# A change to a kernel

A Trainium2 kernel in raw Bass. Each change is traced through the code before it is run; then its result is given, and at the end why.

## The inputs

From the reference program:

~~~python
D_MODEL = 1024
BATCH = 1
SEQ = 1024
DEPTH = 1
D_MIX = D_MODEL
D_ATT = D_MIX // 2
D_CONV = D_MIX - D_ATT
HEAD_DIM = 64
N_HEADS = D_ATT // HEAD_DIM
N_IDX_HEADS = 4
IDX_DIM = 64
TOPK_MAX = 256
CONV_WIDTH = 31
Q_BLOCK = 128
EPS = 1e-6
NEG = -1e30
IN_WIDTHS = (D_ATT, HEAD_DIM, HEAD_DIM, D_ATT, N_IDX_HEADS * IDX_DIM, IDX_DIM, N_IDX_HEADS, 2 * D_CONV, D_CONV)
D_IN = sum(IN_WIDTHS)
SPLIT_POINTS = tuple(int(p) for p in np.cumsum(IN_WIDTHS)[:-1])
kernel_name = "hybrid_dsa_conformer_conv_block"
_drawn_inputs = setup_inputs
def setup_inputs(seed: int = 0) -> dict:
    key = jax.random.key(seed)
    ks = jax.random.split(key, 16)
    nrm = jax.random.normal
    f32 = jnp.float32
    return {
        "x": nrm(ks[0], (BATCH, SEQ, D_MODEL), f32),
        "c": nrm(ks[1], (BATCH, D_MODEL), f32),
        "w_ada": nrm(ks[2], (DEPTH, D_MODEL, 3 * D_MODEL), f32) * (0.5 * D_MODEL ** -0.5),
        "b_ada": nrm(ks[3], (DEPTH, 3 * D_MODEL), f32) * 0.02,
        "g_pre": 1.0 + 0.1 * nrm(ks[4], (DEPTH, D_MODEL), f32),
        "w_in": nrm(ks[5], (DEPTH, D_MODEL, D_IN), f32) * (D_MODEL ** -0.5),
        "w_dw": nrm(ks[6], (DEPTH, CONV_WIDTH, D_CONV), f32) * (CONV_WIDTH ** -0.5),
        "b_dw": nrm(ks[7], (DEPTH, D_CONV), f32) * 0.02,
        "g_cnorm": 1.0 + 0.1 * nrm(ks[8], (DEPTH, D_CONV), f32),
        "b_cnorm": nrm(ks[9], (DEPTH, D_CONV), f32) * 0.02,
        "w_pw2": nrm(ks[10], (DEPTH, D_CONV, D_CONV), f32) * (D_CONV ** -0.5),
        "b_pw2": nrm(ks[11], (DEPTH, D_CONV), f32) * 0.02,
        "w_out": nrm(ks[12], (DEPTH, D_MIX, D_MODEL), f32) * (D_MIX ** -0.5),
        "g_post": 1.0 + 0.1 * nrm(ks[13], (DEPTH, D_MODEL), f32),
    }
def setup_inputs(seed=0):
    import zlib
    import numpy as np
    out = dict(_drawn_inputs(seed))
    spreads = {}
    factors = {'b_dw': 7.373, 'b_cnorm': 8.0, 'b_pw2': 7.541}
    for name, (base, spread) in spreads.items():
        noise = np.random.default_rng([zlib.crc32(name.encode()), seed]).standard_normal(out[name].shape)
        drawn = base * np.exp(spread * noise) if base else spread * noise
        out[name] = __import__('jax').numpy.asarray(drawn.astype(out[name].dtype))
    for name, factor in factors.items():
        out[name] = (out[name] * factor).astype(out[name].dtype)
    return out
~~~

## The kernel

This version passes the check below. Parts that the changes do not touch are left out, as marked.

~~~python
from contextlib import ExitStack
import concourse.bass as bass
from concourse import mybir
ALU = mybir.AluOpType
ACT = mybir.ActivationFunctionType
F32 = mybir.dt.float32
F32R = mybir.dt.float32r
F16 = mybir.dt.float16
BF16 = mybir.dt.bfloat16
I32 = mybir.dt.int32
P = 128
T = 1024
D = 1024
TT = T // P
KC = D // P
HALF = 512
HD = 64
NH = 8
# ... lines 19 to 22 left out
CC = 4
# ... lines 24 to 26 left out
CHUNKS = ["KI", "QI0", "QI1", "G0", "A0", "G1", "A1", "KV", "Q0", "Q1", "G2", "A2", "Q2",
          "Q3", "G3", "A3", "GA0", "GA1", "GA2", "GA3", "GC1", "GC2", "GC3", "GC0"]
AT = {name: n for n, name in enumerate(CHUNKS)}
NCH = len(CHUNKS)
def bank_plan():
    out, n = [], 0
    while n < NCH:
        if CHUNKS[n][0] == "G" and CHUNKS[n][1].isdigit():
            out += [(n, 0), (n + 1, 0), (n, 1), (n + 1, 1)]
            n += 2
        elif n == 0:
            out += [(0, 0), (1, 0), (0, 1), (1, 1)]
            n += 2
        else:
            out += [(n, 0), (n, 1)]
            n += 1
# ... lines 43 to 50 stand in the diff
GROUPS = [(2, 3, 7), (4, 5, 6)]
ORDER = [i for g in GROUPS for i in g]
COL = {i: n for n, i in enumerate(ORDER)}
ROUNDS = 32
def keys(i):
    return (i + 1) * P
def off(i):
    return P * i * (i + 1) // 2
NSMALL = 192
XW = off(TT)
# ... lines 61 to 72 left out
def hybrid_block(nc, x, cols, consts, masks, dist, w_ada, w_in, w_pw2, w_out, out):
    with ExitStack() as ctx:
        nc_base = 16512
        top = 229344
        def at(name, kb, shape, dt=F32):
# ... lines 78 to 83 left out
        K = 1024
# ... lines 85 to 100 left out
        qs = at("qs", oH + 32 * K, [P, NH, T], F32R)
# ... lines 102 to 104 left out
        w_raw = at("w_raw", oW, [P, 2, KC, P])
        w_hi = at("w_hi", oW + 8 * K, [P, 2, KC, P], F32R)
# ... lines 107 to 112 left out
        q_raw = at("q_raw", oQ, [P, CC, T])
# ... lines 114 to 136 left out
        v = at("v", oV, [P, TT, HD])
# ... lines 138 to 153 left out
        q_lo = at("q_lo", oQ, [P, CC, T], F32R)
# ... lines 155 to 178 left out
        def sem(name):
            return ctx.enter_context(nc.semaphore(name))
# ... lines 181 to 183 left out
        s_w = [sem(f"w_loaded_{i}") for i in range(2)]
# ... lines 185 to 194 left out
        s_rx = sem("x_rstd_done")
        s_xn = sem("x_normed")
        s_pool = sem("pool_chain")
        s_dve = sem("dve_chain")
        s_mod = sem("ada_half_multiplied")
        s_part = sem("ada_half_weighted")
        s_row = sem("mod_rows_done")
        s_g1 = sem("mod_ready")
        s_xt = sem("x_transposed")
        s_h32 = sem("h32_ready")
# ... lines 205 to 210 stand in the diff
        s_kilo = sem("ki_lo_ready")
        s_thi = sem("t_hi_ready")
        s_tlo = sem("t_lo_ready")
        s_tanh = sem("tanh_ready")
        s_u = sem("u_half_ready")
        s_wit = sem("wi_transposed")
        s_wi = sem("wi_ready")
        s_idx = sem("index_logits_done")
        s_relu = sem("relu_done")
# ... lines 220 to 224 left out
        s_silu = sem("gate_silu_ready")
# ... lines 226 to 229 left out
        s_q = sem("q_raw_ready")
        s_y = sem("conv_done")
        s_mu = sem("mean_done")
        s_yc = sem("centred")
        s_sq = sem("square_done")
        s_var = sem("variance_done")
        s_std = sem("std_ready")
        s_yn = sem("normed")
        s_zt = sem("z_affine_tanh_ready")
        s_zs = sem("z_silu_ready")
        s_zhi = sem("z_hi_ready")
# ... lines 241 to 247 stand in the diff
        s_gb = sem("gate_broadcast")
        s_gate = sem("gate_rows_ready")
        s_wos = sem("wo_split")
        s_woh = sem("wo_hi_ready")
        s_sc = sem("scores_done")
        s_mx = sem("row_max_ready")
        s_exp = sem("probs_ready")
        s_pt = sem("probs_transposed")
        s_ptc = [sem("pt_copied_by_act"), sem("pt_copied_by_dve")]
# ... lines 257 to 269 left out
        def emptied(eng, b):
# ... lines 271 to 273 left out
            if b >= 2 * NCH:
                eng.wait_ge(s_yconv, b - 2 * NCH + 1)
# ... lines 276 to 284 left out
            elif kind[0] == "Q":
                eng.wait_ge(s_q, len(same))
# ... lines 287 to 334 left out
        def _(sp):
            def store(i):
                sp.wait_ge(s_of, i + 1)
                sp.dma_start(out[i * P:(i + 1) * P, :], xo[:, i % 2, :]).then_inc(s_out[i % 2], 16)
            sp.dma_start(cons[:], consts).then_inc(s_tables, 16)
            sp.dma_start(bits[:], masks).then_inc(s_tables, 16)
            sp.dma_start(colt[:], cols).then_inc(s_tables, 16)
            sp.dma_start(distance[:], dist).then_inc(s_tables, 16)
            def load_x(half):
                for i in range(4 * half, 4 * half + 4):
                    sp.dma_start(xin[:, i, :], x[i * P:(i + 1) * P, :]).then_inc(s_x[i], 16)
            def load_ada(b):
                if b >= 4:
                    sp.wait_ge(s_mod, b - 3)
                    sp.wait_ge(s_part, b - 3)
                sp.dma_start(ada[:, b % 4], w_ada[b]).then_inc(s_ada[b % 4], 16)
            def load_w(c):
                if c >= 2:
                    sp.wait_ge(s_split, c - 1)
                if c < NCH:
                    sp.dma_start(w_raw[:, c % 2], w_in[c]).then_inc(s_w[c % 2], 16)
                else:
                    sp.dma_start(w_raw[:, c % 2, 0:CC, :], w_pw2[c - NCH]).then_inc(s_w[c % 2], 16)
            def stack_qi(m):
                c, half, s = m // 2, m % 2, m % 2
                sl = slice(half * HALF, (half + 1) * HALF)
                sp.wait_ge(s_tlo, m + 1)
                for head, a in ((2 * c, 0), (2 * c + 1, HD)):
                    sp.dma_start(words(qi[0:HD, head, sl]), words(t_hi[a:a + HD, s, :])).then_inc(s_qst[s], 16)
                    sp.dma_start(words(qi[HD:P, head, sl]), words(t_lo[a:a + HD, s, :])).then_inc(s_qst[s], 16)
# ... lines 365 to 376 left out
            sp.wait_ge(s_kilo, 1)
            sp.dma_start(words(ki_hi[HD:P, :]), words(ki_hi[0:HD, :])).then_inc(s_dup, 16)
            sp.dma_start(words(ki_lo[HD:P, :]), words(ki_lo[0:HD, :])).then_inc(s_dup, 16)
            stack_qi(0)
            stack_qi(1)
            load_w(4)
            stack_qi(2)
            stack_qi(3)
            for c in range(5, 16):
                load_w(c)
            sp.wait_ge(s_klo, 1)
            sp.dma_start(words(k_hi[HD:P, :]), words(k_hi[0:HD, :])).then_inc(s_kdup, 16)
            sp.dma_start(words(k_lo[HD:P, :]), words(k_lo[0:HD, :])).then_inc(s_kdup, 16)
# ... lines 390 to 396 stand in the diff
            for c in range(KC):
                if c == CC:
                    sp.wait_ge(s_qs, 32 * CC)
                sp.dma_start(wo_raw[:, c, :], w_out[c * P:(c + 1) * P, :]).then_inc(s_wo[c], 16)
            sp.wait_ge(s_gb, 1)
            for i in range(TT):
                if i >= 2:
                    sp.wait_ge(s_out[i % 2], 16 * (i // 2))
                sp.dma_start(xo[:, i % 2, :], x[i * P:(i + 1) * P, :]).then_inc(s_xo[i % 2], 16)
# ... lines 406 to 408 left out
            for k in range(2):
                sp.wait_ge(s_out[k], 16 * (TT // 2))
        @block.tensor
        def _(pe):
# ... lines 413 to 420 left out
            def ada_rest(m):
                pe.wait_ge(s_part, 2 * (m + 1))
                nc.tensor.matmul(psum[:, ada_bank(m), :], con("mean"), part[:, m % 2, :], start=(m >= 4), stop=True)\
                    .then_inc(s_row, 1)
# ... lines 425 to 436 left out
            for m in range(4):
                ada_half(2 * m)
                ada_half(2 * m + 1)
                ada_rest(m)
# ... lines 441 to 445 left out
            def project(b):
                c, half = BANKS[b]
                sl = slice(half * HALF, (half + 1) * HALF)
                emptied(pe, b - 4)
                pe.wait_ge(s_split, c + 1)
                if b in (0, 2):
                    for p in range(2):
                        pe.wait_ge(s_hlo[p], CC * (half + 1))
                for k in range(KC):
                    for n, (w, h) in enumerate(((w_hi, h_hi), (w_hi, h_lo), (w_lo, h_hi))):
                        last = nc.tensor.matmul(psum[:, b % 4, :], w[:, c % 2, k, :], h[:, k, sl],
                                                start=(k == 0 and n == 0), stop=(k == KC - 1 and n == 2))
                last.then_inc(s_proj, 1)
            project(0)
            for t in range(KC, 12):
                turn_x(t)
# ... lines 462 to 478 stand in the diff
            for e, (i, j) in enumerate(IDX):
                if e == 0:
                    pe.wait_ge(s_wi, 1)
                if e >= 2:
                    pe.wait_ge(s_relu, e - 1)
                for a in range(0, keys(i), HALF):
                    z = min(a + HALF, keys(i))
                    for n, kk in enumerate((ki_hi, ki_lo)):
                        last = nc.tensor.matmul(psum[:, 4 + 2 * (e % 2) + a // HALF, 0:z - a],
# ... lines 488 to 495 stand in the diff
            pe.wait_ge(s_relu, len(IDX))
            for i in range(TT):
                last = nc.tensor.transpose(psum[:, 4 + i // 4, (i % 4) * P:(i % 4 + 1) * P],
                                           kv_raw[:, i * P:(i + 1) * P], ident)
            last.then_inc(s_vt, 1)
            def mean(c):
                pe.wait_ge(s_y, TAPS * (c + 1))
                if c == 0:
                    pe.wait_ge(s_v, 1)
# ... lines 505 to 507 left out
                    if c == CC - 1:
                        last.then_inc(s_mu, 1)
            def variance(half):
                for c in range(CC):
                    m = CC * half + c
                    pe.wait_ge(s_sq, m + 1)
                    nc.tensor.matmul(psum[:, 6 + half, :], con("mean"), sq[:, m % 2, :],
                                     start=(c == 0), stop=(c == CC - 1)).then_inc(s_var, 1)
            for b in range(18, 2 * NCH - 2):
                project(b)
# ... lines 518 to 527 stand in the diff
                    emptied(pe, b - 4)
                    pe.wait_ge(s_split, NCH + m + 1)
                    pe.wait_ge(s_zlo, CC * (half + 1))
                    for k in range(CC):
                        for n, (w, z) in enumerate(((w_hi, z_hi), (w_hi, z_lo), (w_lo, z_hi))):
                            last = nc.tensor.matmul(psum[:, b % 4, :], w[:, (NCH + m) % 2, k, :],
                                                    z[:, k, half * HALF:(half + 1) * HALF],
                                                    start=(k == 0 and n == 0), stop=(k == CC - 1 and n == 2))
                    last.then_inc(s_proj, 1)
            pe.wait_ge(s_qs, 32 * CC)
            pe.wait_ge(s_kdup, 32)
            pe.wait_ge(s_std, 2)
            def scores(n):
# ... lines 541 to 543 left out
                for a in range(0, keys(i), HALF):
                    z = min(a + HALF, keys(i))
                    for m, kk in enumerate((k_hi, k_lo)):
                        last = nc.tensor.matmul(psum[:, 4 + 2 * (n % 2) + a // HALF, 0:z - a],
                                                qs[:, h, i * P:(i + 1) * P], kk[:, a:z], start=(m == 0), stop=(m == 1))
                last.then_inc(s_sc, 1)
            def free_pt(use):
                q = PT_USES.index(use)
# ... lines 552 to 565 left out
            def values(n):
# ... lines 567 to 571 left out
                for blk in range(i + 1):
                    last = nc.tensor.matmul(psum[:, BANK_O, h * HD:(h + 1) * HD], pt[:, n % 2, blk * P:(blk + 1) * P],
# ... lines 574 to 625 left out
        def ring(a, n):
            return psum[:, a:a + 2, :].rearrange("p a b -> p (a b)")[:, 0:n]
        @block.scalar
        def _(act):
            act.wait_ge(s_tables, 64)
            nc.scalar.activation(c_th, col("c", 0, KC), ACT.Tanh, scale=0.5).then_inc(s_cth, 1)
            def x_squares(half):
                for i in range(4 * half, 4 * half + 4):
                    act.wait_ge(s_x[i], 16)
                    if i >= 1:
# ... lines 636 to 646 stand in the diff
                    act.wait_ge(s_hlo[t % 2], t // 2 - 1)
                nc.scalar.activation(h32[:, t % 4, :], psum[:, 4 * half + t % 4, :], ACT.Identity, bias=mod[:, k:k + 1],
                                     scale=g1[:, k:k + 1]).then_inc(s_h32, 1)
            def bank(b):
                c, half = BANKS[b]
                kind = CHUNKS[c]
                src = psum[:, b % 4, :]
                sl = slice(half * HALF, (half + 1) * HALF)
                if kind[0] == "A":
                    return
                act.wait_ge(s_proj, b + 1)
                if kind == "KI":
                    nc.scalar.copy(ki_raw[:, sl], src).then_inc(s_raw, 1)
                elif kind == "KV":
                    nc.scalar.copy(kv_raw[:, sl], src).then_inc(s_raw, 1)
                elif kind[:2] == "QI":
                    m = 2 * int(kind[2]) + half
                    if m >= 2:
                        act.wait_ge(s_qst[m % 2], 64)
                    nc.scalar.copy(t_hi[:, m % 2, :], src).then_inc(s_thi, 1)
                elif kind[0] == "Q":
                    j = int(kind[1])
                    nc.scalar.activation(q_raw[:, j, sl], src, ACT.Identity, scale=con("qscale", j, 1)).then_inc(s_q, 1)
                elif kind[:2] in ("GA", "GC"):
                    dst = (ga if kind[1] == "A" else gc)[:, int(kind[2]), sl]
                    if b - GATES >= 1:
                        act.wait_ge(s_silu, b - GATES)
                    if kind == "GC0" and half == 0:
                        act.wait_ge(s_cnt[0], ROUNDS)
                    if kind == "GC1" and half == 0:
                        act.wait_ge(s_klo, 1)
                        act.wait_ge(s_vt, 1)
                    nc.scalar.activation(dst, src, ACT.Copy, scale=0.5)
                    nc.scalar.activation(tg[:], src, ACT.Tanh, scale=0.5).then_inc(s_gat, 1)
                else:
                    m = 2 * int(kind[1]) + half
                    if m >= 1:
                        act.wait_ge(s_u, m)
# ... lines 685 to 694 stand in the diff
            for e, (i, j) in enumerate(IDX):
                act.wait_ge(s_idx, e + 1)
                if e >= 2:
# ... lines 698 to 705 stand in the diff
                    for i in GROUPS[g]:
                        o = off(i) - off(FIRST + 1)
                        dst = junk_2[:] if i == FIRST else junk[:, o:o + keys(i)]
                        last = nc.scalar.activation(dst, xs[:, off(i):off(i) + keys(i)], ACT.Sign,
                                                    bias=cand_f[:, COL[i]:COL[i] + 1], scale=-1.0,
                                                    accum_out=sums[:, COL[i]:COL[i] + 1])
                    last.then_inc(s_cnt[g], 1)
                    if g == 0 and EARLY + n < DURING:
                        bank(EARLY + n)
                if n == 7:
                    act.wait_ge(s_raw, 4)
                    nc.scalar.copy(k_hi[0:HD, :], kv_raw[0:HD, :]).then_inc(s_khi, 1)
# ... lines 718 to 724 stand in the diff
                for c in range(CC):
                    m = CC * half + c
                    act.wait_ge(s_yc, m + 1)
                    if m >= 2:
                        act.wait_ge(s_var, m - 1)
# ... lines 730 to 742 stand in the diff
                act.wait_ge(s_zs, m + 1)
                if m == 0:
                    act.wait_ge(s_proj, 2 * NCH)
                nc.scalar.copy(z_hi[:, c, sl], yc[:, c, sl]).then_inc(s_zhi, 1)
            for m in range(2 * CC):
                half, c = m // CC, m % CC
                sl = slice(half * HALF, (half + 1) * HALF)
                act.wait_ge(s_yn, m + 1)
                if m >= 2:
                    act.wait_ge(s_zs, m - 1)
# ... lines 753 to 767 stand in the diff
                        w = min(HALF, keys(HEADS[n][0]) - g * HALF)
                        act.wait_ge(s_pt, TURNED[n, g])
                        if n >= 2:
                            act.wait_ge(s_pv, n - 1)
                        nc.scalar.copy(pt[:, n % 2, g * HALF:g * HALF + w], psum[:, BANK_PT, 0:w]).then_inc(s_ptc[0], 1)
            def y_high(i, att):
                sl = slice(i * P, (i + 1) * P)
                if att:
                    act.wait_ge(s_ya, i + 1)
# ... lines 777 to 781 left out
                nc.scalar.copy(dst, src[:, :, sl]).then_inc(s_yhi[att], 1)
# ... lines 783 to 788 left out
            for step in range(STEPS):
# ... lines 790 to 797 left out
                if step < KC:
                    if step == 0:
                        act.wait_ge(s_proj, 2 * (NCH + CC))
                    act.wait_ge(s_wo[step], 16)
                    nc.scalar.copy(wo_hi[:, step, :], wo_raw[:, step, :]).then_inc(s_woh, 1)
                if step == GATE_STEP:
                    act.wait_ge(s_gb, 1)
                    act.wait_ge(s_bias, TT)
                    nc.scalar.copy(gate[:], ring(BANK_OUT, D)).then_inc(s_gate, 1)
# ... lines 807 to 817 left out
        def _(dve):
            link_n = [0]
            def link(ins):
                link_n[0] += 1
                ins.then_inc(s_dve, 1)
                dve.wait_ge(s_dve, link_n[0])
            nc.vector.memset(pw, -0.5)
            nc.vector.memset(u[:, :, 0:PAD], 0.0)
            link(nc.vector.memset(cand_f, 0.0))
            dve.wait_ge(s_tables, 64)
            for name in ("w_dw", "g_cn", "b_cn"):
                w = COLS[name][1]
                link(nc.vector.tensor_scalar(col(name, 0, w), col(name, 0, w), 0.5, None, ALU.mult))
            dve.wait_ge(s_cth, 1)
            link(nc.vector.scalar_tensor_tensor(out=c_act, in0=c_th, scalar=1.0, in1=col("c", 0, KC), op0=ALU.add,
                                                op1=ALU.mult))
            nc.vector.tensor_scalar(c_512, c_act, 256.0, None, ALU.mult)
            link(nc.vector.tensor_scalar(c_act, c_act, 0.5, None, ALU.mult))
            for k in range(KC):
                ins = nc.vector.tensor_scalar(c_rep[:, k, :], con("ident"), 0.0, c_act[:, k:k + 1], ALU.mult, ALU.add)
            ins.then_inc(s_cact, 1)
            def pick(m):
                dve.wait_ge(s_row, m + 1)
                a = CC * ADA[m]
                for j in range(CC):
                    ins = nc.vector.tensor_tensor_reduce(
                        out=picked[:, j, :], in0=psum[:, ada_bank(m), j * P:(j + 1) * P], in1=con("ident"), scale=1.0,
                        scalar=0.0, op0=ALU.mult, op1=ALU.add, accum_out=mod[:, a + j:a + j + 1])
                link(ins)
                link(nc.vector.tensor_tensor(mod[:, a:a + CC], mod[:, a:a + CC], col("b_ada", a, CC), ALU.add))
            def modulation(half):
# ... lines 849 to 851 left out
                nc.vector.scalar_tensor_tensor(out=g1[:, a:a + CC], in0=mod[:, KC + a:KC + a + CC], scalar=1.0,
                                               in1=col("g_pre", a, CC), op0=ALU.add, op1=ALU.mult).then_inc(s_g1, 1)
            def weigh(b):
# ... lines 855 to 858 left out
                for k in range(0 if m >= 4 else CC // 2, CC):
                    kk = CC * (b % 2) + k
                    dst, w = part[:, m % 2, :], c_512[:, kk:kk + 1]
                    if b % 2 == 0 and k in (0, CC // 2) and not (m >= 4 and k > 0):
                        ins = nc.vector.tensor_scalar(dst, ada[:, b % 4, k, :], w, None, ALU.mult)
                    else:
                        ins = nc.vector.scalar_tensor_tensor(out=dst, in0=ada[:, b % 4, k, :], scalar=w, in1=dst,
                                                             op0=ALU.mult, op1=ALU.add)
                    if k < CC - 1:
                        link(ins)
                ins.then_inc(s_part, 1)
                dve.wait_ge(s_part, b + 1)
            def norm_x(half):
                dve.wait_ge(s_rx, half + 1)
                for i in range(4 * half, 4 * half + 4):
                    nc.vector.tensor_scalar(xin[:, i, :], xin[:, i, :], rx[:, i:i + 1], None, ALU.mult)\
# ... lines 875 to 882 left out
            def h_parts(t):
# ... lines 884 to 886 left out
                if t % 2:
                    dve.wait_ge(s_hhi, t + 1)
                    nc.vector.tensor_tensor(h_lo[dst], h32[:, t % 4, :], h_hi[dst], ALU.subtract).then_inc(s_hlo[1], 1)
# ... lines 890 to 899 left out
            bank_1 = BANK_OF[AT["QI0"], 0]
            def bank(b):
                c, half = BANKS[b]
                kind = CHUNKS[c]
                if kind[:2] == "QI":
                    m = 2 * int(kind[2]) + half
                    dve.wait_ge(s_thi, m + 1)
                    nc.vector.tensor_tensor(t_lo[:, m % 2, :], psum[:, b % 4, :], t_hi[:, m % 2, :], ALU.subtract)\
                        .then_inc(s_tlo, 1)
                elif kind[0] == "A":
                    p = int(kind[1])
                    dve.wait_ge(s_proj, b + 1)
                    dve.wait_ge(s_tanh, 2 * p + half + 1)
                    nc.vector.scalar_tensor_tensor(
                        out=u[:, p % 2, PAD + half * HALF:PAD + (half + 1) * HALF], in0=th[:], scalar=1.0,
                        in1=psum[:, b % 4, :], op0=ALU.add, op1=ALU.mult).then_inc(s_u, 1)
            bank(bank_1)
            for b in range(8, 12):
# ... lines 918 to 924 stand in the diff
            gs = slice(2 * KC, 3 * KC)
            nc.vector.scalar_tensor_tensor(out=mod[:, gs], in0=mod[:, gs], scalar=float(HALF), in1=col("g_post", 0, KC),
                                           op0=ALU.mult, op1=ALU.mult).then_inc(s_g1, 1)
            dve.wait_ge(s_wi, 1)
            for e, (i, j) in enumerate(IDX):
                dve.wait_ge(s_relu, e + 1)
                dst = xs[:, off(i):off(i) + keys(i)]
                r, w = rl[:, e % 2, 0:keys(i)], wi[:, NI * i + j:NI * i + j + 1]
                if j == 0:
                    nc.vector.tensor_scalar(dst, r, w, None, ALU.mult).then_inc(s_acc, 1)
                else:
# ... lines 936 to 943 stand in the diff
                if k == 0:
                    dve.wait_ge(s_u, 2 * (c + 1))
                    ins = nc.vector.tensor_scalar(yc[:, c, :], src, w, col("b_dw", c), ALU.mult, ALU.add)
                else:
                    dve.wait_ge(s_y, TAPS * c + k)
                    ins = nc.vector.scalar_tensor_tensor(out=yc[:, c, :], in0=src, scalar=w, in1=yc[:, c, :],
                                                         op0=ALU.mult, op1=ALU.add)
                ins.then_inc(s_y, 1)
            def span(g):
                return slice(3 * g, 3 * g + 3)
            def update(n, g):
                dve.wait_ge(s_cnt[g], n + 1)
                link(nc.vector.tensor_tensor(cond[:, span(g)], sums[:, span(g)], con("few", 3 * g, 3), ALU.is_le))
                link(nc.vector.copy_predicated(found[:, span(g)], cond[:, span(g)], cand[:, span(g)]))
# ... lines 958 to 964 left out
            for n in range(ROUNDS):
# ... lines 966 to 969 left out
                if EARLY + n < DURING:
                    bank(EARLY + n)
# ... lines 972 to 975 left out
                if n == 8:
                    dve.wait_ge(s_khi, 1)
                    nc.vector.tensor_tensor(k_lo[0:HD, :], kv_raw[0:HD, :], k_hi[0:HD, :], ALU.subtract)\
                        .then_inc(s_klo, 1)
            def count_above(dst):
                for i in ORDER:
# ... lines 982 to 984 left out
                    link(ins)
            def mask(i):
                a, w = COL[i], keys(i)
                xi, t, r = xs[:, off(i):off(i) + w], tie[:, 0:w], run[:, 0:w]
                link(nc.vector.tensor_scalar(t, xi, found_f[:, a:a + 1], None, ALU.is_equal))
                link(nc.vector.tensor_tensor_scan(r, t, t, 0.0, ALU.add, ALU.max))
                link(nc.vector.scalar_tensor_tensor(out=t, in0=r, scalar=above[:, a:a + 1], in1=t, op0=ALU.is_le,
                                                    op1=ALU.mult))
# ... lines 993 to 995 left out
            for m in range(2 * CC):
# ... lines 997 to 999 left out
                nc.vector.tensor_tensor(yc[:, c, sl], yc[:, c, sl], psum[:, 4 + half, :], ALU.subtract)\
                    .then_inc(s_yc, 1)
            dve.wait_ge(s_y, CC * TAPS)
            link(nc.vector.tensor_scalar(itmp, found, 0x7F800000, None, ALU.bitwise_and))
            link(nc.vector.tensor_scalar(f_tmp, itmp, 0.0, None, ALU.is_gt))
            link(nc.vector.tensor_tensor(found_f, found_f, f_tmp, ALU.mult))
            count_above(above)
            link(nc.vector.tensor_scalar(f_tmp, found_f, 0.0, 2.0, ALU.is_ge, ALU.mult))
            link(nc.vector.tensor_scalar(cand, f_tmp, -1.0, None, ALU.add))
            link(nc.vector.tensor_tensor(cand, found, cand, ALU.add))
            link(nc.vector.tensor_scalar(cond, above, float(TOPK), None, ALU.is_ge))
            link(nc.vector.copy_predicated(found, cond, cand))
            for half in range(2):
                dve.wait_ge(s_std, half + 1)
                link(nc.vector.reciprocal(rstd[:, half, :], rstd[:, half, :]))
                for c in range(CC):
                    sl = slice(half * HALF, (half + 1) * HALF)
                    dve.wait_ge(s_yc, CC * half + c + 1)
                    ins = nc.vector.tensor_tensor(yc[:, c, sl], yc[:, c, sl], rstd[:, half, :], ALU.mult)
                    ins.then_inc(s_yn, 1)
            dve.wait_ge(s_yn, 2 * CC)
            def z_low(m):
                half, c = m // CC, m % CC
                sl = slice(half * HALF, (half + 1) * HALF)
                dve.wait_ge(s_zhi, m + 1)
                nc.vector.tensor_tensor(z_lo[:, c, sl], yc[:, c, sl], z_hi[:, c, sl], ALU.subtract).then_inc(s_zlo, 1)
            for m in range(2 * CC):
                half, c = m // CC, m % CC
                sl = slice(half * HALF, (half + 1) * HALF)
                dve.wait_ge(s_zt, m + 1)
                nc.vector.scalar_tensor_tensor(out=yc[:, c, sl], in0=zt[:, m % 2, :], scalar=1.0, in1=yc[:, c, sl],
                                               op0=ALU.add, op1=ALU.mult).then_inc(s_zs, 1)
# ... lines 1032 to 1042 stand in the diff
                mask_after = {0: 2, 1: 3, 2: 4}.get(m)
                for half in range(2):
                    b = 2 * NCH + 2 * m + half
                    sl = slice(half * HALF, (half + 1) * HALF)
                    dve.wait_ge(s_proj, b + 1)
                    dve.wait_ge(s_silu, 16)
                    nc.vector.scalar_tensor_tensor(out=gc[:, m, sl], in0=psum[:, b % 4, :], scalar=col("b_pw2", m),
                                                   in1=gc[:, m, sl], op0=ALU.add, op1=ALU.mult).then_inc(s_yconv, 1)
                if mask_after is not None:
                    mask(mask_after)
# ... lines 1053 to 1061 left out
            def normalise(i):
                dve.wait_ge(s_exp, NH * (i + 1))
                link(nc.vector.reciprocal(rden, denom[:, NH * (i % 2):NH * (i % 2 + 1)]))
# ... lines 1065 to 1067 left out
                nc.vector.tensor_tensor(o_sb[:].rearrange("p (h d) -> p h d", h=NH),
                                        psum[:, BANK_O, :].rearrange("p (h d) -> p h d", h=NH),
                                        rden.rearrange("p (h a) -> p h a", a=1).broadcast_to([P, NH, HD]), ALU.mult)\
                    .then_inc(s_o, 1)
            def gate_attention(i):
                dve.wait_ge(s_ot, i + 1)
                dve.wait_ge(s_silu, 16)
                dst = ga[:, :, i * P:(i + 1) * P]
                nc.vector.tensor_tensor(dst, psum[:, BANK_PT, :].rearrange("p (c t) -> p c t", c=CC), dst, ALU.mult)\
                    .then_inc(s_ya, 1)
            def y_low(i, att):
# ... lines 1079 to 1081 left out
                nc.vector.tensor_tensor(yt_lo[:, rows, :], src[:, :, sl], yt_hi[:, rows, :], ALU.subtract)\
                    .then_inc(s_ylo[att], 1)
            def gate_output(i):
                dve.wait_ge(s_osq, i + 1)
                r = ring(out_bank(i), D)
                nc.vector.tensor_tensor(r, r, gate[:], ALU.mult).then_inc(s_og, 1)
            def finish(i):
# ... lines 1089 to 1091 left out
                nc.vector.scalar_tensor_tensor(out=xo[:, i % 2, :], in0=ring(out_bank(i), D), scalar=orr[:, i:i + 1],
                                               in1=xo[:, i % 2, :], op0=ALU.mult, op1=ALU.add).then_inc(s_of, 1)
            dve.wait_ge(s_proj, 2 * (NCH + CC))
            for step in range(STEPS):
# ... lines 1096 to 1101 left out
                if step < NU:
# ... lines 1103 to 1111 left out
                    link(nc.vector.tensor_tensor_reduce(
# ... lines 1113 to 1115 left out
                    nc.vector.tensor_scalar(nb[:, step % 2:step % 2 + 1], m, -2.0 ** -(h + 1), None,
                                            ALU.mult).then_inc(s_mx, 1)
# ... lines 1118 to 1121 left out
                if step == GATE_STEP - 4:
                    for k in range(KC):
                        ins = nc.vector.tensor_scalar(diag[:, k, :], con("ident"),
                                                      mod[:, 2 * KC + k:2 * KC + k + 1], None, ALU.mult)
# ... lines 1126 to 1142 left out
        def _(pool):
            link_n = [0]
            def link(ins):
                link_n[0] += 1
                ins.then_inc(s_pool, 1)
                pool.wait_ge(s_pool, link_n[0])
            def rstd_of(dst, squares):
                link(nc.gpsimd.tensor_scalar(ms[:, 0:dst.shape[1]], squares, 1.0 / D, EPS, ALU.mult, ALU.add))
                return nc.gpsimd.tensor_tensor(dst, ms[:, 0:dst.shape[1]], pw[:, 0:dst.shape[1]], ALU.pow)
            def split(c):
                pool.wait_ge(s_w[c % 2], 16 * (c // 2 + 1))
# ... lines 1154 to 1160 stand in the diff
                c, half = BANKS[b]
                dst = (ga if CHUNKS[c][1] == "A" else gc)[:, int(CHUNKS[c][2]), half * HALF:(half + 1) * HALF]
                pool.wait_ge(s_gat, b - GATES + 1)
                link(nc.gpsimd.tensor_tensor(tg[:], tg[:], dst, ALU.mult))
                nc.gpsimd.tensor_tensor(dst, tg[:], dst, ALU.add).then_inc(s_silu, 1)
            def h_low(t):
                pool.wait_ge(s_hhi, t + 1)
                dst = (slice(None), t % KC, slice((t // KC) * HALF, (t // KC + 1) * HALF))
                nc.gpsimd.tensor_tensor(h_lo[dst], h32[:, t % 4, :], h_hi[dst], ALU.subtract).then_inc(s_hlo[0], 1)
            pool.wait_ge(s_ss, 4)
            pool.wait_ge(s_cact, 1)
            rstd_of(rx[:, 0:4], ss[:, 0:4]).then_inc(s_rx, 1)
# ... lines 1173 to 1182 stand in the diff
                split(c)
            for n, i in enumerate(range(FIRST, TT)):
                pool.wait_ge(s_acc, NI * (n + 1))
                a = off(i) + i * P
                nc.gpsimd.affine_select(out=xs[:, a:a + P], in_=xs[:, a:a + P], compare_op=ALU.is_ge, fill=NEG,
                                        base=0, pattern=[[-1, P]], channel_multiplier=1).then_inc(s_caus, 1)
            for i in range(FIRST):
                a = off(i)
                link(nc.gpsimd.tensor_copy(xs[:, a:a + keys(i)], distance[:, 7 * P - i * P:7 * P - i * P + keys(i)]))
                nc.gpsimd.affine_select(out=xs[:, a + i * P:a + keys(i)], in_=xs[:, a + i * P:a + keys(i)],
                                        compare_op=ALU.is_ge, fill=NEG, base=0, pattern=[[-1, P]],
                                        channel_multiplier=1).then_inc(s_bias, 1)
            def select(i):
                w = keys(i)
                xi = xs[:, off(i):off(i) + w]
                pool.wait_ge(s_sel, i - FIRST + 1)
                link(nc.gpsimd.tensor_scalar(xi, xi, -1.0, -NEG, ALU.add, ALU.mult))
# ... lines 1200 to 1205 stand in the diff
                        silu(b)
            for i in range(FIRST, 5):
                select(i)
            for c in range(KC):
                pool.wait_ge(s_woh, c + 1)
                nc.gpsimd.tensor_tensor(wo_lo[:, c, :], wo_raw[:, c, :], wo_hi[:, c, :], ALU.subtract)\
                    .then_inc(s_wos, 1)
                if c in (0, 2, 4):
                    select(5 + c // 2)
# ... lines 1215 to 1219 left out
def tables():
# ... lines 1221 to 1230 left out
    put("qscale", 2.0 ** (2 * np.arange(CC)[None, :] + (p >= HD) + 1) * HD ** -0.5)
# ... lines 1232 to 1235 left out
def kernel(**inputs):
# ... lines 1237 to 1251 left out
    q, k, v, g_att, q_i, k_i, w_i, glu, g_conv = np.split(w, np.cumsum(widths)[:-1], axis=1)
    parts = {"KI": np.concatenate([k_i, w_i, np.zeros((D, HD - NI), w.dtype)], axis=1),
# ... lines 1254 to 1272 left out
~~~

## The check

Each version is built for the chip and then run in the instruction-level simulator with its race detector on. The run must end, and the outputs must be finite and agree with the reference within bounds. A version can fail by a data race, a semaphore race, a deadlock, NaN or inf, wrong values, a read of memory that it has not written, or a refusal by the build. The simulator fills memory that was never written with NaN and refuses most reads of bytes that still belong to an earlier tile.

## Change 1, to the kernel above

~~~diff
--- before.py
+++ after.py
@@ -43,8 +43,9 @@
     return out
 BANKS = bank_plan()
 ADA = [0, 2, 1, 3, 4, 5]
-EARLY = 12
-DURING = 44
+EARLY = 10
+DURING = 42
+BY_ACT = (1, 2, 3, 4)
 GATES = 32
 LAST_OF = {c: max(b for b, (x, _) in enumerate(BANKS) if x == c) for c in range(NCH)}
 BANK_OF = {x: b for b, x in enumerate(BANKS)}
@@ -205,6 +206,7 @@
         s_hhi = sem("h_hi_ready")
         s_hlo = [sem("h_lo_ready_even"), sem("h_lo_ready_odd")]
         s_split = sem("w_split")
+        s_wh = sem("w_hi_by_act")
         s_proj = sem("proj_bank_done")
         s_raw = sem("raw_evacuated")
         s_kihi = sem("ki_hi_ready")
@@ -241,7 +243,7 @@
         s_zlo = sem("z_lo_ready")
         s_yconv = sem("conv_branch_ready")
         s_qhi = sem("q_hi_ready")
-        s_qlo = sem("q_lo_ready")
+        s_qlo = [sem("q_lo_by_dve"), sem("q_lo_by_pool")]
         s_sel = sem("selection_ready")
         s_bias = sem("bias_ready")
         s_diag = sem("gate_diagonal_ready")
@@ -390,7 +392,7 @@
             for c in range(16, NCH + CC):
                 load_w(c)
             for j in range(CC):
-                sp.wait_ge(s_qlo, j + 1)
+                sp.wait_ge(s_qlo[j // 2], j % 2 + 1)
                 sp.dma_start(words(qs[HD:P, 2 * j, :]), words(q_lo[0:HD, j, :])).then_inc(s_qs, 16)
                 sp.dma_start(words(qs[0:HD, 2 * j + 1, :]), words(q_lo[HD:P, j, :])).then_inc(s_qs, 16)
             sp.wait_ge(s_zlo, 2 * CC)
@@ -462,17 +464,17 @@
             project(1)
             for t in range(12, 16):
                 turn_x(t)
-            for b in range(2, EARLY - 2):
+            for b in range(2, 6):
                 project(b)
-                if b == 5:
-                    ada_rest(4)
-                    ada_rest(5)
+            ada_rest(4)
+            ada_rest(5)
             pe.wait_ge(s_raw, 2)
             pe.wait_ge(s_g1, 3)
             for i in range(TT):
                 last = nc.tensor.transpose(psum[:, 4 + i // 4, (i % 4) * P:(i % 4 + 1) * P],
                                            ki_raw[:, i * P:(i + 1) * P], ident)
             last.then_inc(s_wit, 1)
+            project(6)
             pe.wait_ge(s_dup, 32)
             for k in range(2):
                 pe.wait_ge(s_qst[k], 128)
@@ -488,8 +490,8 @@
                                                 qi[:, j, i * P:(i + 1) * P], kk[:, a:z],
                                                 start=(n == 0), stop=(n == 1))
                 last.then_inc(s_idx, 1)
-                if e in (4, 12):
-                    project(10 + (e == 12))
+                if e in (4, 11, 18):
+                    project(7 + e // 7)
             for b in range(EARLY, 18):
                 project(b)
             pe.wait_ge(s_raw, 4)
@@ -518,10 +520,10 @@
                 if b in (26, 32, 40):
                     mean((b - 25) // 7)
             mean(CC - 1)
+            variance(0)
+            variance(1)
             project(46)
-            variance(0)
             project(47)
-            variance(1)
             for m in range(CC):
                 for half in range(2):
                     b = 48 + 2 * m + half
@@ -636,11 +638,17 @@
                         act.wait_ge(s_ss, i)
                     nc.scalar.activation(x_sq[:], xin[:, i, :], ACT.Square, accum_out=ss[:, i:i + 1])\
                         .then_inc(s_ss, 1)
+            def w_high(c):
+                act.wait_ge(s_w[c % 2], 16 * (c // 2 + 1))
+                if c >= 2:
+                    act.wait_ge(s_proj, LAST_OF[c - 2] + 1)
+                nc.scalar.copy(w_hi[:, c % 2], w_raw[:, c % 2]).then_inc(s_wh, 1)
             x_squares(0)
             for t in range(16):
                 half, k = t // KC, t % KC
                 if t == KC:
                     x_squares(1)
+                    w_high(1)
                 act.wait_ge(s_g1, 1 if t < 4 else 2)
                 act.wait_ge(s_xt, t + 1)
                 if t >= 4:
@@ -685,10 +693,14 @@
                     nc.scalar.activation(th[:], src, ACT.Tanh, scale=0.5).then_inc(s_tanh, 1)
             for b in range(3):
                 bank(b)
+            w_high(2)
             act.wait_ge(s_raw, 2)
             nc.scalar.copy(ki_hi[0:HD, :], ki_raw[0:HD, :]).then_inc(s_kihi, 1)
-            for b in range(3, EARLY - 2):
-                bank(b)
+            bank(3)
+            w_high(3)
+            bank(4)
+            bank(5)
+            w_high(4)
             act.wait_ge(s_wit, 1)
             nc.scalar.copy(wi.rearrange("p (t h) -> p t h", t=TT),
                            ring(4, T).rearrange("p (t c) -> p t c", t=TT)[:, :, HD:HD + NI]).then_inc(s_wi, 1)
@@ -698,8 +710,8 @@
                     act.wait_ge(s_acc, e - 1)
                 nc.scalar.activation(rl[:, e % 2, 0:keys(i)], ring(4 + 2 * (e % 2), keys(i)), ACT.Relu)\
                     .then_inc(s_relu, 1)
-                if e == 10:
-                    bank(10)
+                if e in (3, 14):
+                    bank(6 if e == 3 else 8)
             for n in range(ROUNDS):
                 for g in range(2):
                     act.wait_ge(s_cand[g], n + 1)
@@ -718,7 +730,6 @@
                 if n == 10:
                     act.wait_ge(s_vt, 1)
                     nc.scalar.copy(v[:], ring(4, T).rearrange("p (t c) -> p t c", t=TT)[:, :, HD:P]).then_inc(s_v, 1)
-            bank(44)
             for g in range(2):
                 act.wait_ge(s_cnt[g], ROUNDS)
             def square(half):
@@ -730,13 +741,17 @@
                     nc.scalar.activation(sq[:, m % 2, :], yc[:, c, half * HALF:(half + 1) * HALF], ACT.Square)\
                         .then_inc(s_sq, 1)
             square(0)
-            bank(45)
             square(1)
-            bank(46)
-            act.wait_ge(s_var, 2 * CC)
             for half in range(2):
+                act.wait_ge(s_var, CC * (half + 1))
                 nc.scalar.activation(rstd[:, half, :], psum[:, 6 + half, :], ACT.Sqrt, bias=con("eps"))\
                     .then_inc(s_std, 1)
+            bank(42)
+            bank(43)
+            def q_high(j):
+                act.wait_ge(s_q, 2 * CC)
+                nc.scalar.copy(qs[0:HD, 2 * j, :], q_raw[0:HD, j, :])
+                nc.scalar.copy(qs[HD:P, 2 * j + 1, :], q_raw[HD:P, j, :]).then_inc(s_qhi, 1)
             def z_high(m):
                 half, c = m // CC, m % CC
                 sl = slice(half * HALF, (half + 1) * HALF)
@@ -753,15 +768,13 @@
                 nc.scalar.activation(zt[:, m % 2, :], yc[:, c, sl], ACT.Tanh, bias=col("b_cn", c), scale=col("g_cn", c))
                 nc.scalar.activation(yc[:, c, sl], yc[:, c, sl], ACT.Identity, bias=col("b_cn", c),
                                      scale=col("g_cn", c)).then_inc(s_zt, 1)
-                if m == 0:
-                    bank(47)
+                if m < 4:
+                    bank(44 + m)
                 if m >= 1:
                     z_high(m - 1)
+                if m >= CC:
+                    q_high(m - CC)
             z_high(2 * CC - 1)
-            for j in range(CC):
-                act.wait_ge(s_q, 2 * CC)
-                nc.scalar.copy(qs[0:HD, 2 * j, :], q_raw[0:HD, j, :])
-                nc.scalar.copy(qs[HD:P, 2 * j + 1, :], q_raw[HD:P, j, :]).then_inc(s_qhi, 1)
             def copy_groups(n):
                 for g in groups(n):
                     if OWNER[n, g] == 0:
@@ -918,7 +931,7 @@
                 weigh(b)
             dve.wait_ge(s_kihi, 1)
             nc.vector.tensor_tensor(ki_lo[0:HD, :], ki_raw[0:HD, :], ki_hi[0:HD, :], ALU.subtract).then_inc(s_kilo, 1)
-            for b in range(bank_1 + 1, EARLY - 2):
+            for b in range(bank_1 + 1, 6):
                 bank(b)
             pick(4)
             pick(5)
@@ -936,8 +949,8 @@
                     dve.wait_ge(s_acc, e)
                     nc.vector.scalar_tensor_tensor(out=dst, in0=r, scalar=w, in1=dst, op0=ALU.mult, op1=ALU.add)\
                         .then_inc(s_acc, 1)
-                if e == 18:
-                    bank(11)
+                if e in (9, 21):
+                    bank(7 if e == 9 else 9)
             taps = [0]
             def tap(c, k):
                 src, w = u[:, c % 2, k:k + T], col("w_dw", TAPS * c + k)
@@ -1032,11 +1045,11 @@
                 if m >= 1:
                     z_low(m - 1)
             z_low(2 * CC - 1)
-            for j in range(CC):
+            for j in range(CC // 2):
                 dve.wait_ge(s_qhi, j + 1)
                 nc.vector.tensor_tensor(q_lo[0:HD, j, :], q_raw[0:HD, j, :], qs[0:HD, 2 * j, :], ALU.subtract)
                 nc.vector.tensor_tensor(q_lo[HD:P, j, :], q_raw[HD:P, j, :], qs[HD:P, 2 * j + 1, :], ALU.subtract)\
-                    .then_inc(s_qlo, 1)
+                    .then_inc(s_qlo[0], 1)
             count_above(above)
             link(nc.vector.tensor_scalar(above, above, -1.0, float(TOPK), ALU.mult, ALU.add))
             for m in range(CC):
@@ -1154,7 +1167,10 @@
                 if c >= 2:
                     pool.wait_ge(s_proj, LAST_OF[c - 2] + 1 if c - 2 < NCH else 2 * (c - 2) + 2)
                 n = KC if c < NCH else CC
-                link(nc.gpsimd.tensor_scalar(w_hi[:, c % 2, 0:n, :], w_raw[:, c % 2, 0:n, :], 1.0, None, ALU.mult))
+                if c in BY_ACT:
+                    pool.wait_ge(s_wh, BY_ACT.index(c) + 1)
+                else:
+                    link(nc.gpsimd.tensor_copy(w_hi[:, c % 2, 0:n, :], w_raw[:, c % 2, 0:n, :]))
                 nc.gpsimd.tensor_tensor(w_lo[:, c % 2, 0:n, :], w_raw[:, c % 2, 0:n, :], w_hi[:, c % 2, 0:n, :],
                                         ALU.subtract).then_inc(s_split, 1)
             def silu(b):
@@ -1173,10 +1189,10 @@
             split(0)
             for t in range(0, KC, 2):
                 h_low(t)
-            split(1)
             pool.wait_ge(s_rx, 1)
             pool.wait_ge(s_ss, 8)
             rstd_of(rx[:, 4:8], ss[:, 4:8]).then_inc(s_rx, 1)
+            split(1)
             for t in range(KC, 16, 2):
                 h_low(t)
             for c in range(2, 7):
@@ -1200,6 +1216,12 @@
                 nc.gpsimd.tensor_tensor(xi, xi, distance[:, 7 * P - i * P:7 * P - i * P + w], ALU.add)\
                     .then_inc(s_bias, 1)
             for c in range(7, NCH + CC):
+                if c == NCH + 2:
+                    for j in range(CC // 2, CC):
+                        pool.wait_ge(s_qhi, j + 1)
+                        nc.gpsimd.tensor_tensor(q_lo[0:HD, j, :], q_raw[0:HD, j, :], qs[0:HD, 2 * j, :], ALU.subtract)
+                        nc.gpsimd.tensor_tensor(q_lo[HD:P, j, :], q_raw[HD:P, j, :], qs[HD:P, 2 * j + 1, :],
+                                                ALU.subtract).then_inc(s_qlo[1], 1)
                 split(c)
                 for b in range(GATES, 2 * NCH):
                     if BANKS[b][0] == c - 2:
~~~

### Trace

**Step 1. Hunks.**
- Constants: EARLY 10, DURING 42, `BY_ACT`.
- New `s_wh`; `s_qlo` becomes a pair.
- SP: the `q_lo` to `qs` DMAs wait `s_qlo[j // 2]`.
- PE: projections 2..5, transposes, `project(6)`, then 7, 8, 9 inside IDX.
- PE: both `variance` calls before `project(46)`.
- ACT: `w_high(c)` writes `w_hi` for c = 1..4.
- ACT: banks 3..5 interleaved with `w_high`; banks 6, 8 in IDX.
- ACT: `bank(44)` removed; Sqrt per half; banks 42, 43; `q_high` and banks 44..47 in the z loop.
- DVE: banks up to 5; banks 7, 9 in IDX; `q_lo` for j = 0, 1.
- Pool: `split` uses `s_wh` or `tensor_copy`; `split(1)` later; `q_lo` for j = 2, 3 before `split(26)`.

**Step 2. Bank table.** b0 (KI,0), b1 (QI0,0), b2 (KI,1), b3 (QI0,1), b4 and b5 QI1, b6 G0h0, b7 A0h0, b8 G0h1, b9 A0h1, b10..13 G1/A1, 14..15 KV, 16..19 Q0/Q1, 20..23 G2/A2, 24..27 Q2/Q3, 28..31 G3/A3, 32..39 GA, 40..45 GC1..GC3, 46..47 GC0. LAST_OF: 0→2, 1→3, 2→5, 3→8, 4→9.

**Step 3. Coverage.** PE: e = 4, 11, 18 give 7+0, 7+1, 7+2 = 7, 8, 9, then `range(10, 18)`. Every bank is projected once, in order. ACT: 0..5, 6, 8, rounds n = 0..31 give 10..41, then 42, 43, 44..47; 7 and 9 are A banks and return at once. DVE: A banks 7 and 9 in IDX, the rest in rounds. IDX is not printed; six tiles × NI = 4 gives 24 entries, so e = 21 exists. Counts agree.

**Step 4. `w_high`.** `w_high(1)` waits `s_w[1] >= 16` and writes slot 1 first. `w_high(2)` waits `s_proj >= 3`, `w_high(3)` waits `>= 4`, `w_high(4)` waits `>= 6`; these cover the PE reads of each slot. Does Pool's `split(c-2)` still read `w_hi` then? Each of those projections waited `s_split >= c+1` for its chunk, so the read has ended. `load_w(c+2)` waits `s_split >= c+1`, which follows `s_wh`, so `w_raw` is protected. `s_wh` has one producer. ACT writing the F32R `w_hi` is a 4-byte SBUF write; the Trainium skill does not say anything against it. No fault here.

**Step 5. Start-up cycles.** `w_high(1)` at t = 8 needs `load_w(1)`, which has no `s_split` wait; its place on SP lies in lines left out. `split(1)` needs `s_ss >= 8` and `s_wh >= 1`, both raised at t = 8 before ACT's later waits. `project(1)` precedes `turn_x(12..15)` and needs `split(1)` only. `project(2)` needs the odd-half `h_low`, which follows `split(1)` on Pool. `w_high(3)` needs `load_w(3)`, printed nowhere, but before `s_kilo` it needs only `split(1)`. `w_high(4)` needs `load_w(4)`, after `stack_qi(1)`, which needs `s_tlo >= 2` from DVE `bank(3)`, and `s_split >= 3`. ACT `bank(4)` waits `s_qst[0] >= 64` from `stack_qi(0)`. `load_w(4)` precedes `stack_qi(2)`. All are satisfiable.

**Step 6. IDX phase.** `project(6)` needs `split(3)`. `project(7)` at e = 4 needs `emptied(3)` and `split(4)`, neither of which depends on ACT's work in IDX. `project(8)` reads chunk 3 in slot 1. ACT `bank(8)` at e = 14 waits `s_u >= 1`, from DVE `bank(7)` at e = 9, and `s_proj >= 9`, from e = 11. DVE `bank(9)` at e = 21 waits `s_tanh >= 2` and `s_proj >= 10`. `project(9)` at e = 18 needs `emptied(5)`. Pool `split(5)` waits `s_proj >= 9` and `split(6)` waits `>= 10`, both raised inside IDX, before the causal selects. No cycle.

**Step 7. Rounds and tail.** ACT `bank(40)` falls in round 30 and `bank(41)` in round 31. PE has `mean(2)` after b = 40 and `mean(3)` after b = 45. `project(45)` waits `emptied(41)`, met in round 31. `project(44)` needs `emptied(40)`, and `split(22)` needs `s_proj >= 42`. Pool order: `split(21)`, silu 38/39, `split(22)`, silu 40/41, `split(23)` (waits `s_proj >= 44`), silu 42/43. `bank(41)` waits `s_silu >= 9`, meaning silu(40), after `split(22)`. That needs `project(41)`, which needs `emptied(37)`, so it is met. `bank(40)` needs silu(39), after `split(21)`, which waits `s_proj >= 40`. So `mean(3)`, the squares, the variances and the Sqrt proceed without banks 42+.
The tap schedule sits in left-out lines. In the printed lines, `u` slot reuse has no guard other than DVE order together with DVE's own waits, such as `s_y` in `tap`. Moving EARLY by two brings A1 to rounds 1 and 3, A2 to rounds 11 and 13, and A3 to rounds 19 and 21. A2 overwrites slot 0 and needs the taps of c = 0 finished. That cannot be decided from the printed lines.
The `n == 7` copy needs `bank(15)`, now in round 5. The `n == 10` copy needs `s_vt`, which follows `project(17)`. Both are met.

**Step 8. Banks 42..47.** `project(46)` needs `emptied(42)` and `split(23)`; both are met after Sqrt. `bank(43)` needs silu(42). `bank(44)` needs silu(43). `bank(45)` at m = 1 waits `s_silu >= 13`, meaning silu(44), which comes after `split(24)`, which waits `s_proj >= LAST_OF[22]+1 = 46`; met. `z_high(0)` at m = 1 waits `s_proj >= 48`; `project(47)` needs `emptied(43)`, met. `bank(47)` needs silu(46), after `split(25)` (`s_proj >= 48`). No cycle.

**Step 9. Pool `q_lo`.** At c = 26 Pool waits `s_qhi >= 3, 4`, raised at m = 6, 7 in the z loop, which needs neither `split(26)` nor later silus. `project` 48.. needs `s_zlo`. Each semaphore of the pair has one producer. The first Pool subtract carries no increment; the second does, and the two touch different partitions.

**Step 10. Earlier `q_high`.** `qs` is placed at `oH + 32 * K`, with 8 × 1024 × 4 = 32 KiB, in the region named for h. `h_hi` and `h_lo` take 32 KiB each, so it plausibly covers one of them; those placements are not printed. Last h readers are projections up to 47, and `z_high(0)` at m = 1 waited `s_proj >= 48` before `q_high(0)` at m = 4. That closes the h overlap. Whether `zt`, `z_hi`, `z_lo`, `sq` or `rstd` share those bytes is not printed. The wait `sp.wait_ge(s_zlo, 2 * CC)` guards `wo_raw`, not `qs`.
`q_lo` aliases `q_raw` at `oQ`, written in place. Pool writes j = 2, 3 after `s_qhi`, which covers both ACT copies only if the first copy completes in order; ScalarE's queue is strict FIFO per the Trainium skill, "PSUM — Partial Sum Buffer".

**Step 11. Dropped waits.** The Sqrt for half 0 reads bank 6 after `s_var >= 4`, while `variance(1)` writes bank 7, a different bank. `bank(44)` no longer precedes `square`. `square(0)` writes `sq` after `s_cnt` waits and `s_yc`; the latter follows `mean(3)`, after `project(45)`. The ACT gate writes of 42..45 now come later, which only delays them. `bank(40)` and `bank(41)` now write `gc` inside rounds 30 and 31, guarded by `s_klo` and `s_vt`; only GC0 carries the `s_cnt[0]` guard, so only its slot appears tied to the rounds. `rstd` is now written before silu 42..45 use `tg`; any alias is not printed.

**Step 12. Weighing.** No printed line yields a cycle, a missing producer or an unguarded overlap. The open points are the unprinted tap schedule against `u` and the unprinted placements. The riskiest new access is `q_high` writing `qs` inside the z loop, closed by `act.wait_ge(s_proj, 2 * NCH)` in `z_high(0)`. The forecast is a pass, with a data race the next likeliest.

Verdict before the run: it passes the check (chance of passing: 62 in 100).

### Result

The version failed with a data race.

~~~text
RaceCondition: Serialization hazard (Pool instruction with Q7 core 4 reading SBUF partitions 64-79 then Pool instruction with Q7 core 0 reading SBUF partitions 64-79): the earlier instruction is Pool instruction #107 and engine Pool is only synchronized with Pool instructions through #106 when the current instruction issues; two Q7 cores both reading, or both writing, the same 16 SBUF partitions at the same time can corrupt data and hang the Pool engine (seen on trn2 hardware). Make the Pool engine wait for the earlier instruction's completion before it issues the current one.
Earlier instruction:
I-6617 :  PL TensorTensor wait:S[pool_chain]>=42 out=[dt.float32@gc_77_set+512:[[4096, 128], [1, 512]]] in=[dt.float32@tg_103_set:[[512, 128], [1, 512]], dt.float32@gc_77_set+512:[[4096, 128], [1, 512]]] op=AluOpType.add  update:S[gate_silu_ready]++1
Current instruction:
I-6620 :  PL TensorTensor out=[dt.float32r@q_lo_106_set+264192:[[4096, 64], [1, 1024]]] in=[dt.float32@q_raw_65_set+264192:[[4096, 64], [1, 1024]], dt.float32r@qs_53_set+529408:[[8192, 64], [1, 1024]]] op=AluOpType.subtract  update:S[q_lo_by_pool]++1
~~~

## Trying a fix

The message pairs #107, a 128-partition add in silu, with the `q_lo[HD:P, j, :]` subtract. Cores count from the operand's start partition, so partitions 64-79 belong to core 4 in the add and core 0 in the subtract. The add's `gc` offset 512 and the `BANKS[b][0] == c - 2` loop make it silu(47), run after `split(25)`. The added Pool block follows at c = 26 and waits only on ACT's `s_qhi`; Pool is synchronized through #106. The repair must await silu(47), whose increment makes `s_silu` 16. The same slip follows the block: `split(26)` starts its copy at partition 0, while the last subtract's core 0 may still use 64-79. Waiting on `s_qlo[1]` after each pair mends that exit. Both semaphores already mark these completions and keep the work on Pool.

~~~diff
--- before.py
+++ after.py
@@ -1218,4 +1218,5 @@
             for c in range(7, NCH + CC):
                 if c == NCH + 2:
+                    pool.wait_ge(s_silu, 2 * NCH - GATES)
                     for j in range(CC // 2, CC):
                         pool.wait_ge(s_qhi, j + 1)
@@ -1223,4 +1224,5 @@
                         nc.gpsimd.tensor_tensor(q_lo[HD:P, j, :], q_raw[HD:P, j, :], qs[HD:P, 2 * j + 1, :],
                                                 ALU.subtract).then_inc(s_qlo[1], 1)
+                        pool.wait_ge(s_qlo[1], j - CC // 2 + 1)
                 split(c)
                 for b in range(GATES, 2 * NCH):
~~~

The entry wait counts the sixteen silus of banks 32..47, all issued before c = 26, and the later waits count 1 and 2, so Pool awaits only its own earlier work and no cycle arises. Within a pair the halves are disjoint, and the exit wait separates the upper half from `split(26)`. The remaining risk is a second fault: the earlier `qs` writes may share bytes with tensors whose placements are left out, or another wait may fall short. A pass is more likely than not. Chance of passing: 77 in 100.

The patched version passed the check.

The run confirms that the two waits end the reported hazard and that no later fault stops the check; the patched version was not run on a chip. The patch cures the fault. Each boundary wait gives up only the overlap of adjacent Pool instructions, and the whole change stays. At j = 2 the second wait orders more than needed, since the next lower half touches other partitions and the next upper half gives the same cores the same partitions. No run tested either wait alone.

## Why change 1 failed

The deciding rule comes from the message: two Q7 cores must not both read, or both write, the same 16 partitions at once, even in different tensors. The Trainium skill, "GPSIMD Engine Reference", agrees that consecutive Pool instructions are no barrier between cores. The message reports corruption and hangs on trn2. Before the change DVE ran these subtracts, and Pool's neighbouring `silu` and `split` both started at partition 0.

The trace in hindsight. Step 9 went wrong: "the two touch different partitions" compared the subtracts only with each other. It never looked at the Pool instructions before and after the block, and order within Pool does not separate its cores. Its remark that the z loop needs no "later silus" addressed a cycle; it did not ask whether `s_qhi` covers `silu(47)`. `[HD:P]` was also a new start partition among the printed Pool operands.

Step 12's claim of no "unguarded overlap" is therefore false. The bank table of step 2 and the `s_silu` and `s_proj` counts of steps 7 and 8 hold. The trace named no second fault; its open points (`u` reuse, placements) stand unchanged in the patched version, which passed.

To carry over. When Pool compute instructions have operands that start at different partitions, check each one against the earlier Pool instructions whose completion Pool has not awaited. Count the cores from each operand's start partition. If two different cores would both read, or both write, the same 16 partitions, Pool needs a wait on the earlier instruction's completion before it issues the later one, even when the tensors differ.
